# A change to a kernel

A Trainium2 kernel in Tile. Each change is traced through the code before it is run; then its result is given, and at the end why.

## The inputs

From the reference program:

~~~python
D_MODEL = 1024
BATCH = 1
SEQ = 256
DEPTH = 2
GRID_W = 64
CTX_LEN = 256
HEAD_DIM = 64
Q_BLOCK = 128
D_FF = 2816
N_MOD = 9
ROPE_BASE = 10000.0
EPS = 1e-6
NEG = -1e30
A_HEADS = 8
A_KV_HEADS = 2
A_WINDOW = 128
B_HEADS = 4
B_V_DIM = 2 * HEAD_DIM
C_HEADS = 8
C_Q_RANK = 768
C_KV_RANK = 256
C_NOPE = 64
C_ROPE = 32
C_V = 64
D_HEADS = 8
D_WIN_ROWS = 8
D_WIN_COLS = 16
N_EVEN = (DEPTH + 1) // 2
N_ODD = DEPTH // 2
AB_SPLITS = (A_HEADS * HEAD_DIM, B_HEADS * 2 * HEAD_DIM, A_KV_HEADS * HEAD_DIM, A_KV_HEADS * HEAD_DIM, B_HEADS * 2 * HEAD_DIM, B_HEADS * B_V_DIM)
AB_Q_WIDTH = AB_SPLITS[0] + AB_SPLITS[1]
AB_IN = sum(AB_SPLITS)
AB_OUT = A_HEADS * HEAD_DIM + B_HEADS * B_V_DIM
CD_SPLITS = (C_Q_RANK, D_HEADS * HEAD_DIM, C_KV_RANK + C_ROPE, D_HEADS * HEAD_DIM, D_HEADS * HEAD_DIM)
CD_Q_WIDTH = CD_SPLITS[0] + CD_SPLITS[1]
CD_IN = sum(CD_SPLITS)
CD_OUT = C_HEADS * C_V + D_HEADS * HEAD_DIM
NORM_EPS = 1e-6
D_FF_2 = 2752
A_HEADS_2 = 6
A_WIDTH = 384
def setup_inputs(seed=0):
    out = dict(first_inputs(seed))
    for name, value in second_inputs(seed + 1).items():
        if name != "x":
            out[name + "_2"] = value
    return out
def setup_inputs(seed=0):
    import zlib
    import numpy as np
    out = dict(_drawn_inputs(seed))
    spreads = {}
    factors = {'a_q_norm': 8.0,
     'a_k_norm': 8.0,
     'a_sink': 8.0,
     'b_q_norm': 4.565,
     'b_k_norm': 4.424,
     'b_lambda_q1': 6.615,
     'b_lambda_k1': 8.0,
     'b_lambda_q2': 5.075,
     'b_lambda_k2': 7.941,
     'c_q_a_norm': 8.0,
     'c_kv_a_norm': 5.801,
     'c_q_nope_norm': 8.0,
     'c_q_rope_norm': 8.0,
     'c_k_nope_norm': 8.0,
     'c_k_rope_norm': 8.0,
     'd_q_norm': 8.0,
     'd_k_norm': 8.0,
     'd_rpb': 3.79,
     'ffn1_norm_2': 2.958,
     'rwkv_k_k_2': 7.21,
     'rwkv_k_a_2': 4.365,
     'rwkv_ln_w_2': 5.464,
     'rwkv_ln_b_2': 8.0,
     'rwkv_vres_mu_2': 11.185,
     'rwkv_v0_2': 16.687,
     'dsa_kv_norm_2': 6.484,
     'ffn2_norm_2': 4.386,
     'final_norm_2': 7.886}
    for name, (base, spread) in spreads.items():
        noise = np.random.default_rng([zlib.crc32(name.encode()), seed]).standard_normal(out[name].shape)
        drawn = base * np.exp(spread * noise) if base else spread * noise
        out[name] = jnp.asarray(drawn.astype(out[name].dtype))
    for name, factor in factors.items():
        out[name] = (out[name] * factor).astype(out[name].dtype)
    return out
~~~

## The kernel

This version passes the check below. Parts that the changes do not touch are left out, as marked.

~~~python
import math
from contextlib import ExitStack
import numpy as np
import concourse.bass as bass
import concourse.tile as tile
from concourse import mybir
from concourse._compat import with_exitstack
from concourse.masks import make_identity
F32 = mybir.dt.float32
F32R = mybir.dt.float32r
I32 = mybir.dt.int32
AF = mybir.ActivationFunctionType
# ... lines 13 to 15 left out
P = 128
D = 1024
KT = D // P
S = 256
T2 = 2 * S
NF = 22
NH = NF // 2
CH = 2048
# ... lines 24 to 38 left out
TAKEN = -3.3e38
N_SLOT = 18
LANES = {"gi": 8, "gx": 4}
N_RKV = 9
BANKS = {"mm": 3, "pj": 2, "pr": 1, "ax": 2}
TURN = ("mm", "pj", "mm", "pr", "mm", "pj")
def offsets(spec):
    o, n = {}, 0
    for name, w in spec:
        o[name] = (n, n + w)
        n += w
    return o, n
ROW, ROW_N = {}, []
for spec in (ROW_SPEC[:9], ROW_SPEC[9:]):
    o, n = offsets(spec)
    ROW.update(o)
    ROW_N.append(n)
COL, COL_N = offsets(COL_SPEC)
CON, CON_N = offsets(CON_SPEC)
LAM0 = 0.8 - 0.6 * math.exp(-0.3 * 0)
class Net:
    def __init__(s, ctx, tc, a):
        s.tc, s.nc, s.a, s.ctx = tc, tc.nc, a, ctx
        nc = s.nc
        s.cst = ctx.enter_context(tc.tile_pool(name="cst", bufs=1))
        s.ps = ctx.enter_context(tc.tile_pool(name="ps", bufs=1, space=PSUM))
        s.ident = s.cst.tile([P, P], F32, name="ident")
        make_identity(nc, s.ident)
        s.ones = s.cst.tile([P, P], F32, name="ones")
        nc.vector.memset(s.ones, 1.0)
        s.side = []
        s.turn = 0
        s.sqa, s.rs, s.rcs = [None, None], [None, None], [None, None]
        s.epst = s.cst.tile([P, 1], F32, name="epst")
        nc.vector.memset(s.epst, EPS)
        s.epsg = s.cst.tile([P, 1], F32, name="epsg")
        nc.vector.memset(s.epsg, 64e-5)
        s.colt = s.cst.tile([P, COL_N], F32, name="colt")
        nc.sync.dma_start(s.colt, a["colc"])
        s.colh = s.cst.tile([P, COL_N], F32, name="colh")
# ... lines 79 to 85 stand in the diff
        s.nrm = ctx.enter_context(s.tc.tile_pool(name=name + "nrm", bufs=1))
        s.small = ctx.enter_context(s.tc.tile_pool(name=name + "small", bufs=4))
        s.hp = ctx.enter_context(s.tc.tile_pool(name=name, bufs=1))
    def bank(s, tag, n):
        return s.ps.tile([P, 512], F32, name=tag, tag=tag, bufs=BANKS[tag])[:, :n]
    def mm(s, n=512):
        s.turn = (s.turn + 1) % len(TURN)
        return s.bank(TURN[s.turn], n)
    def ax(s, n=512):
        return s.bank("ax", n)
    def raw(s, src, n):
        t = s.wraw.tile([P, CH], F32, name="wr", tag="wr")
        s.nc.sync.dma_start(t[:, :n], src)
        return t
    def chunk(s, src, n=CH, unit=P):
        t = s.raw(src, n)
        size = -(-n // unit // 4) * unit
        parts = []
        for a in range(0, n, size):
            m = min(size, n - a)
            h = s.wspl.tile([P, CH // 4], F32R, name="wh", tag="wh")
            l = s.wspl.tile([P, CH // 4], F32R, name="wl", tag="wl")
            s.split(h[:, :m], l[:, :m], t[:, a:a + m])
            parts.append((h, l))
        def w(a, m=P):
            i, a = a // size, a % size
            return tuple(v[:, a:a + m] for v in parts[i])
        return w
    def split(s, h, l, x):
        s.nc.scalar.activation(h, x, AF.Copy)
        s.nc.vector.tensor_tensor(l, x, h.bitcast(F32), OP.subtract)
    def mm3(s, out, l, r, start, stop):
        nc = s.nc
        (lh, ll), (rh, rl) = l, r
        nc.tensor.matmul(out, lh, rh, start=start, stop=False)
        nc.tensor.matmul(out, lh, rl, start=False, stop=False)
        nc.tensor.matmul(out, ll, rh, start=False, stop=stop)
    def sq_add(s, dt, u):
        nc = s.nc
        x = s.x[u][:, dt]
        if dt == 0:
            s.sqa[u] = (s.hp if u else s.cst).tile([P, S], F32, name=f"sqa{u}", tag=f"sqa{u}", bufs=1)
            nc.scalar.activation(s.sqa[u], x, AF.Square)
        else:
            t = s.nrm.tile([P, S], F32, name="sqt", tag="h1", bufs=3)
# ... lines 131 to 139 stand in the diff
        p = s.bank(tag, 2 * m) if tag else s.ax(2 * m)
        rhs = s.ones[:, 0:2] if heads == 1 else s.m_bones[:, 0:P:64]
        for t in range(m):
            nc.tensor.matmul(p[:, 2 * t:2 * t + 2], acc[:, t * P:(t + 1) * P], rhs, start=True, stop=True)
        r = s.small.tile([P, 8], F32, name="rc", tag=f"rc{tag}")[:, :2 * m] if out is None else out
        if floor is None:
            nc.scalar.activation(r, p, AF.Sqrt, bias=s.epst if eps == EPS else s.epsg, scale=1.0 / n)
        else:
            nc.scalar.activation(r, p, AF.Sqrt)
            nc.vector.tensor_scalar(r, r, floor, None, op0=OP.max)
        nc.vector.reciprocal(r, r)
        return r
    def rstd(s, acc, n, heads=1, tag=None, **kw):
        return s.spread(s.token_rstd(acc, n, heads, tag=tag, **kw), acc.shape[-1], heads, tag)
    def spread(s, r, T, heads=1, tag=None):
        nc = s.nc
        q = s.bank(tag, T) if tag else s.ax(T)
        w = P // heads
        for t in range(T // P):
            for h in range(heads):
                nc.tensor.matmul(q[h * w:(h + 1) * w, t * P:(t + 1) * P],
                                 r[:, 2 * t + h:2 * t + h + 1].to_broadcast([P, w]), s.ident,
                                 start=True, stop=True, tile_position=(0, h * w))
        return q
    def mod_setup(s):
        nc = s.nc
        s.cv = s.hp.tile([P, KT, 2], F32, name="cv")
        nc.sync.dma_start(s.cv, s.a["cT"])
        nc.scalar.activation(s.cv, s.cv, AF.Silu)
        s.bmod = s.hp.tile([P, 2, 72], F32, name="bmod")
        nc.sync.dma_start(s.bmod, s.a["bmodT"])
        s.mod = [s.hp.tile([P, 72, 2], F32, name=f"mod{l}") for l in range(2)]
    def mods(s, l, i):
        nc = s.nc
        pick = s.mp.tile([P, 2, 32], F32, name="pick", tag="pick")
        nc.gpsimd.memset(pick, 0.0)
        for u in range(2):
            nc.gpsimd.memset(pick[:, u, u:u + 1], 1.0)
        acc = [s.mp.tile([P, D], F32, name=f"macc{u}", tag=f"macc{u}") for u in range(2)]
        for k0 in range(0, KT, 2):
            w = s.mp.tile([P, CH], F32, name="wm", tag="wm", bufs=2).rearrange("p (k c) -> p k c", k=2)
            nc.sync.dma_start(w, s.a["w_mod"][l, k0 * P:(k0 + 2) * P, i * D:(i + 1) * D]
                              .rearrange("(k p) c -> p k c", p=P))
            for k in range(2):
                for u in range(2):
                    c = s.cv[:, k0 + k, u:u + 1]
                    for h in (slice(0, D // 2), slice(D // 2, D)):
                        if k0 + k == 0:
                            nc.scalar.activation(acc[u][:, h], w[:, k, h], AF.Copy, scale=c)
                        else:
                            nc.vector.scalar_tensor_tensor(acc[u][:, h], w[:, k, h], c, acc[u][:, h],
                                                           op0=OP.mult, op1=OP.add)
            if k0 + 2 < KT:
                yield
        p = s.ax(S)
        for u in range(2):
            for j in range(4):
                nc.tensor.matmul(p[32 * j:32 * j + 32], pick[:, u], acc[u][:, j * S:(j + 1) * S],
                                 start=(u == 0), stop=(u == 1), tile_position=(0, 32 * j))
        m = s.nrm.tile([P, 512], F32, name="mrow", tag="t1", bufs=2)[:, :S]
        nc.scalar.activation(m, p, AF.Copy)
        q = s.ax(S)
        for b in range(2):
            nc.tensor.transpose(q[:, b * P:(b + 1) * P], m[:, b * P:(b + 1) * P], s.ident)
        q = q.rearrange("p (b j m) -> p j b m", b=2, j=4)[:, :, :, 0:2]
        v = s.mod[l][:, 8 * i:8 * i + 8, :]
        b = s.bmod[:, l, 8 * i:8 * i + 8].rearrange("p (j b) -> p j b", b=2)
        nc.vector.tensor_tensor(v.rearrange("p (j b) m -> p j b m", b=2), q,
                                b[:, :, :, None].to_broadcast([P, 4, 2, 2]), OP.add)
        if i % 3 == 1:
            nc.vector.tensor_scalar(v, v, 1.0, None, op0=OP.add)
        if i in (2, 8):
            nc.vector.tensor_scalar(v, v, 0.5, None, op0=OP.mult)
        yield
    def tick(s):
        while s.side:
            try:
                next(s.side[0])
                return
            except StopIteration:
                s.side.pop(0)
    def drain(s):
        while s.side:
            s.tick()
    def mcol(s, l, i, dt, u):
# ... lines 225 to 231 stand in the diff
    def h_block(s, l, i, dt, u):
        nc = s.nc
        c = slice(u * S, (u + 1) * S)
        t = s.nrm.tile([P, S], F32, name="ht", tag="h1", bufs=3)
        sh, hh = s.mcol(l, i, dt, u), s.hh[:, dt, c]
        nc.vector.scalar_tensor_tensor(t, s.x[u][:, dt], s.mcol(l, i + 1, dt, u), s.rs[u], op0=OP.mult, op1=OP.mult)
        nc.scalar.activation(hh, t, AF.Identity, bias=sh)
        nc.vector.scalar_tensor_tensor(s.hl[:, dt, c], t, sh, hh.bitcast(F32), op0=OP.add, op1=OP.subtract)
    def start(s):
        nc = s.nc
        c32 = s.mp.tile([P, KT, 32], F32, name="c32")
        nc.gpsimd.memset(c32, 0.0)
        nc.gpsimd.tensor_copy(c32[:, :, 0:2], s.cv)
        gus = [(s.mm(), s.mm()), (s.mm(), s.mm()), (s.mm(), s.mm())]
        todo = []
        nc.sync.dma_start(s.x[0], s.a["xT"][0])
        with s.tc.tile_pool(name="st", bufs=1) as sp:
            for i in range(0, KT, 2):
                p = s.ax(P)
                for v in range(2):
                    w = sp.tile([P, KT, 2 * P], F32, name="ws", tag="ws", bufs=4)
                    c = v * D + i * P
                    nc.sync.dma_start(w, s.a["w_mod"][0, :, c:c + 2 * P].rearrange("(k p) c -> p k c", p=P))
                    for k in range(KT):
                        for j in range(2):
                            q = 64 * v + 32 * j
                            nc.tensor.matmul(p[q:q + 32], c32[:, k], w[:, k, j * P:(j + 1) * P],
                                             start=(k == 0), stop=(k == KT - 1), tile_position=(0, q))
                wr = sp.tile([P, 3, 2, 2 * P], F32, name="wg", tag="wg", bufs=3)
                for j in range(3):
                    nc.sync.dma_start(wr[:, j], s.a["f_gu"][0, j].rearrange("p (m c) -> p m c", m=2)[:, :, i * P:(i + 2) * P])
                m = s.nrm.tile([P, 512], F32, name="mrow", tag="t1", bufs=2)[:, :P]
                nc.scalar.activation(m, p, AF.Copy)
                q = s.ax(P)
                nc.tensor.transpose(q, m, s.ident)
                q = q.rearrange("p (v b m) -> p v b m", v=2, b=2)[:, :, :, 0:2]
                for v in range(2):
                    dt = slice(8 * v + i, 8 * v + i + 2)
                    nc.vector.scalar_tensor_tensor(s.mod[0][:, dt], q[:, v], float(v),
                                                   s.bmod[:, 0, dt, None].to_broadcast([P, 2, 2]), op0=OP.add, op1=OP.add)
                ws = []
                for u in range(2):
# ... lines 274 to 280 left out
                    if i == 0:
                        if u == 0:
                            ws = s.start_w(wr)
                        todo.append((i, ws, slice(u * S, (u + 1) * S)))
                    if i == 0 and u == 0:
                        s.start_gu(gus, *todo.pop(0))
                if i:
                    ws = s.start_w(wr)
                    todo.append((i, ws, slice(0, T2)))
                    s.start_gu(gus, *todo.pop(0))
            s.start_gu(gus, *todo.pop(0))
        return gus
    def start_w(s, wr):
        out = []
        for j in range(3):
            h, l = (s.wspl.tile([P, CH // 4], F32R, name=n, tag=n) for n in ("wh", "wl"))
            s.split(h, l, wr[:, j].rearrange("p m c -> p (m c)"))
            out.append((h, l))
        return out
    def start_gu(s, gus, i, ws, t):
        hh, hl = s.hh, s.hl
        for j, (h, l) in enumerate(ws):
            for m in range(2):
                for k in range(2):
                    c = slice((2 * m + k) * P, (2 * m + k + 1) * P)
                    s.mm3(gus[j][m][:, t], (h[:, c], l[:, c]), (hh[:, i + k, t], hl[:, i + k, t]),
                          i + k == 0 and t.start == 0, i + k == KT - 1)
    def ffn(s, gu, dn, units, upd, r=None, first=()):
        nc, tc, hh, hl = s.nc, s.tc, s.hh, s.hl
        T = units * S
        cols = [slice(0, T)]
        halves = [slice(u * S, (u + 1) * S) for u in range(units)]
        with tc.tile_pool(name="act", bufs=1) as ap:
            for half in range(2):
                acts = []
                for j in range(NH):
                    if r is not None and half * NH + j == NF - 1:
                        acts.append(s.half_act(ap, gu[NF - 1], r))
                        continue
                    if half == 0 and j < len(first):
                        g, u = first[j]
                    else:
                        w = s.chunk(gu[half * NH + j])
                        g, u = s.mm(T), s.mm(T)
                        for c in (halves if half + j == 0 else cols):
                            for m, o in ((0, g), (1, u)):
# ... lines 327 to 332 stand in the diff
                        nc.scalar.activation(sg, g, AF.Silu)
                        nc.vector.tensor_tensor(a, u, sg, OP.mult)
                    else:
                        nc.vector.tensor_tensor(a, g, r, OP.mult)
                        nc.scalar.activation(sg, a, AF.Silu)
                        t = ap.tile([P, T], F32, name="tv", tag="tv", bufs=2)
                        nc.vector.tensor_tensor(t, u, r, OP.mult)
                        nc.vector.tensor_tensor(a, t, sg, OP.mult)
                    ah = ap.tile([P, T], F32R, name="ah", tag="ah", bufs=NH + 1)
                    al = ap.tile([P, T], F32R, name="al", tag="al", bufs=NH + 1)
                    s.split(ah, al, a)
                    acts.append((ah, al))
                    if half or not first or j >= 5:
                        s.tick()
                split = half == 1 and units == 2
                for d0 in range(0, KT, 2):
                    ws = [s.chunk(dn[half, d0 + i], NH * P) for i in range(2)]
                    ps = [s.mm(T) for i in range(2)]
                    for c, i in ([(c, i) for c in halves for i in range(2)] if split and d0 == KT - 2
                                 else [(cols[0], i) for i in range(2)]):
                        for j, (ah, al) in enumerate(acts):
                            if al is None:
                                for n, v in enumerate(ws[i](j * P)):
                                    nc.tensor.matmul(ps[i][:, c], v, ah[:, c], start=False, stop=(n == 1))
                            else:
                                s.mm3(ps[i][:, c], ws[i](j * P), (ah[:, c], al[:, c]), j == 0, j == NH - 1)
                        for u in range(units):
                            if c.start <= u * S < c.stop:
                                upd(d0 + i, u, ps[i][:, u * S:(u + 1) * S], half == 1)
                    s.tick()
                    s.tick()
    def half_act(s, ap, gu, r):
        nc = s.nc
        w = s.chunk(gu[:, :KT * P], KT * P)
        p = s.mm(S)
        for k in range(KT):
            s.mm3(p, w(k * P), (s.hh[:, k, :S], s.hl[:, k, :S]), k == 0, k == KT - 1)
        a, sg, t = (ap.tile([P, S], F32, name=n, tag=n, bufs=2)[0:64] for n in ("av", "sg", "tv"))
        nc.vector.tensor_tensor(a, p[0:64], r[0:64], OP.mult)
        nc.scalar.activation(sg, a, AF.Silu)
# ... lines 373 to 375 left out
        nc.scalar.activation(ah[0:64], a, AF.Copy)
        nc.vector.tensor_tensor(ah[64:128], a, ah[0:64].bitcast(F32), OP.subtract)
        return ah, None
    def upd1(s, l, i):
        def f(dt, u, p, last):
            x = s.x[u][:, dt]
            s.nc.vector.scalar_tensor_tensor(x, p, s.mcol(l, i, dt, u), x, op0=OP.mult, op1=OP.add)
            if last:
                s.sq_add(dt, u)
                s.nxt(dt, u)
# ... lines 386 to 397 left out
    def head_norm(s, y, nh, d, gain, rope, t, w, out=None, bufs=2):
        nc = s.nc
        n = nh * d
        out = y.rearrange("p (h d) -> p h d", d=d) if out is None else out
# ... lines 402 to 409 left out
        if rope is None:
# ... lines 411 to 416 left out
        nc.vector.tensor_tensor(o3, y3, c[:, t, None, :].to_broadcast([P, nh, d]), OP.mult)
        f = d // 4
        y5 = y.rearrange("p (h a j i) -> p h a j i", a=2, j=2, i=f)
        r5 = r.rearrange("p (h a j i) -> p h a j i", a=2, j=2, i=f)
        s4 = sn[:, t].rearrange("p (a j i) -> p a j i", a=2, j=2)
        for j in range(2):
            nc.gpsimd.tensor_tensor(r5[:, :, :, j], y5[:, :, :, 1 - j],
                                    s4[:, None, :, j].to_broadcast([P, nh, 2, f]), OP.mult)
        nc.vector.tensor_tensor(out, o3, r3, OP.add)
        return y
    def rope_tables(s, tab, gain, d, name):
        nc = s.nc
        f = d // 4
        c = s.atc.tile([P, 2, d], F32, name=name + "c", tag=name + "c")
        sn = s.atc.tile([P, 2, d], F32, name=name + "s", tag=name + "s")
        nc.vector.tensor_tensor(c, tab[:, :, 0], gain[:, None, :].to_broadcast([P, 2, d]), OP.mult)
        t5 = tab[:, :, 1].rearrange("p t (a j i) -> p t a j i", a=2, j=2)
        s5 = sn.rearrange("p t (a j i) -> p t a j i", a=2, j=2)
        g4 = gain.rearrange("p (a j i) -> p a j i", a=2, j=2)
        for t in range(2):
            for j in range(2):
                nc.vector.tensor_tensor(s5[:, t, :, j], t5[:, t, :, j], g4[:, :, 1 - j], OP.mult)
        return c, sn
    def blocks_T(s, y, nb, tag="ax"):
        p = s.bank(tag, 512)
        for b in range(nb):
            s.nc.tensor.transpose(p[:, b * P:(b + 1) * P], y[:, b * P:(b + 1) * P], s.ident)
        return p[:, :nb * P].rearrange("p (b t) -> p b t", b=nb)
    def put_k(s, ke, ko, p, t):
        c = slice(t * P, (t + 1) * P)
        s.nc.scalar.activation(ke[0:64, :, c], p[0:64], AF.Copy)
        s.nc.vector.tensor_copy(ko[64:128, :, c], p[64:128])
    def zeroed(s, pool, nb, n, name):
        ke = pool.tile([P, nb, n], F32, name=name + "e", tag=name + "e")
        ko = pool.tile([P, nb, n], F32, name=name + "o", tag=name + "o")
        s.nc.gpsimd.memset(ke[64:128], 0.0)
        s.nc.gpsimd.memset(ko[0:64], 0.0)
        return ke, ko
    def in_proj(s, wd, groups, post, w):
        nc = s.nc
# ... lines 457 to 471 stand in the diff
        T = units * S
        halves = [slice(u * S, (u + 1) * S) for u in range(units)]
        for c in range(4):
            w = s.chunk(wd[c], CH, 256)
            ps = [s.mm(T) for j in range(2)]
            for t, j in ([(t, j) for t in halves for j in range(2)] if c == 3 else [(slice(0, T), j) for j in range(2)]):
                for k in range(KT):
                    s.mm3(ps[j][:, t], w(k * 256 + j * P), (yh[k][:, t], yl[k][:, t]), k == 0, k == KT - 1)
                for u in range(units):
                    if t.start <= u * S < t.stop:
                        upd(2 * c + j, u, ps[j][:, u * S:(u + 1) * S], True)
    def exps(s, w, ss, nm, scale=1.0):
        den = s.small.tile([P, 2], F32, name="den", tag="den")
        out = []
        for e, sc in enumerate(ss):
            n = sc.shape[-1]
            p = w.tile([P, 512], F32, name="pe", tag="pe", bufs=4)[:, :n]
            s.nc.scalar.activation(p, sc, AF.Exp, bias=nm[:, e:e + 1], scale=scale, accum_out=den[:, e:e + 1])
            out.append(p)
        return out, den
    def p_T(s, p, pt, t, eng):
        nk = p.shape[-1] // P
        b = s.blocks_T(p, nk)
        c = slice(t * P, (t + 1) * P)
        if eng == 0:
            s.nc.scalar.activation(pt[:, :nk, c], b, AF.Copy)
        else:
            s.nc.vector.tensor_copy(pt[:, :nk, c], b)
    def mix0(s, upd):
        nc, tc = s.nc, s.tc
        s.rw = 512
        with ExitStack() as cx:
            s.atc = cx.enter_context(tc.tile_pool(name="atc", bufs=1))
            k = s.atc
            s.rowt = k.tile([P, ROW_N[0]], F32, name="rowt")
            nc.sync.dma_start(s.rowt, s.a["row0"])
            tab = k.tile([P, 2, 2, 64], F32, name="ropeh")
            nc.sync.dma_start(tab, s.a["rope_head"])
            msk = k.tile([P, 2, P], F32, name="wmask")
            nc.sync.dma_start(msk, s.a["win_mask"])
# ... lines 512 to 537 left out
            with tc.tile_pool(name="inp", bufs=1) as w:
                def post(name, t, p):
                    n = p.shape[-1]
                    tt = t if t < 2 else None
                    if name == "bv":
                        nc.scalar.activation(vB[:, t], p, AF.Copy)
                        return
                    y = w.tile([P, 512], F32, name="yr", tag="yr", bufs=3)[:, :n]
                    nc.scalar.activation(y, p, AF.Copy)
# ... lines 547 to 552 left out
                    if name == "aq":
                        nc.scalar.activation(qA[:, :, c], b, AF.Copy)
                    elif name == "bq":
                        nc.scalar.activation(qB[:, :, c], b, AF.Copy)
# ... lines 557 to 564 left out
            with tc.tile_pool(name="att", bufs=1) as w:
# ... lines 566 to 601 left out
                for h in range(4):
                    for seg in range(2):
# ... lines 604 to 620 left out
                        p = s.ax(S)
                        for kk in range(nk):
                            nc.tensor.matmul(p, vB[:, k0 + kk, h * P:(h + 1) * P], pt[:, kk],
                                             start=(kk == 0), stop=(kk == nk - 1))
                        nc.scalar.activation(yb[:, h, seg * S:(seg + 1) * S], p, AF.Copy)
                for h in range(4):
                    sq = s.nrm.tile([P, T2], F32, name="ysq", tag="t1", bufs=2)
                    nc.scalar.activation(sq, yb[:, h], AF.Square)
                    r = s.rstd(sq, P)
                    nc.vector.scalar_tensor_tensor(yb[:, h], yb[:, h], gsub, r, op0=OP.mult, op1=OP.mult)
                    s.split(yh[:, 4 + h], yl[:, 4 + h], yb[:, h])
            s.out_proj(s.a["ab_out"], *([y[:, b] for b in range(KT)] for y in (yh, yl)), 2, upd)
    def mix1(s, upd):
        nc, tc, hh, hl = s.nc, s.tc, s.hh, s.hl
        s.rw = 256
        with ExitStack() as cx:
            s.atc = cx.enter_context(tc.tile_pool(name="atd", bufs=1))
            k = s.atc
            s.rowt = k.tile([P, ROW_N[1]], F32, name="rowt")
            nc.sync.dma_start(s.rowt, s.a["row1"])
            tab = k.tile([P, 2, 2, 32], F32, name="ropem")
            nc.sync.dma_start(tab, s.a["rope_mla"])
            rq = s.rope_tables(tab, s.row("c_q_rope_norm"), 32, "rcq")
            rk = s.rope_tables(tab, s.row("c_k_rope_norm"), 32, "rck")
            gd = k.tile([P, 64], F32, name="gd")
            nc.vector.tensor_scalar(gd, s.row("d_q_norm"), 0.125, None, op0=OP.mult)
            qC = k.tile([P, 8, S], F32, name="qC")
            kC = k.tile([P, 8, T2], F32, name="kC")
            vC = k.tile([P, 4, 512], F32, name="vC")
            qDe, qDo = s.zeroed(k, 4, S, "qD")
            kD = k.tile([P, 4, T2], F32, name="kD")
            vD = k.tile([P, 4, 512], F32, name="vD")
            krt = k.tile([P, 4, 32], F32, name="krt")
            def latent(w, c0, nb, T, gain):
                lh = w.tile([P, nb, T], F32R, name="lh")
                ll = w.tile([P, nb, T], F32R, name="ll")
                acc = s.nrm.tile([P, T], F32, name="lacc", tag="t1", bufs=2)
                for b in range(nb):
                    if b % 2 == 0:
                        wc = s.chunk(s.a["cd_t"][c0 + b // 2])
# ... lines 661 to 666 stand in the diff
                    if b == 0:
                        nc.scalar.activation(acc, p, AF.Square)
                    else:
                        t = s.nrm.tile([P, T], F32, name="lsq", tag="t1", bufs=2)
                        nc.scalar.activation(t, p, AF.Square)
                        nc.vector.tensor_tensor(acc, acc, t, OP.add)
                rc = w.tile([P, 2 * T // P], F32, name="rc")
                return lh, ll, s.token_rstd(acc, nb * P, out=rc)
            def put96(src, dst, t):
                c = slice(t * P, (t + 1) * P)
                for g in range(2):
                    p = s.ax()
                    for h in range(4):
                        nc.tensor.transpose(p[:96, h * P:(h + 1) * P], src[:, 4 * g + h, :], s.ident)
                    nc.scalar.activation(dst[:96, 4 * g:4 * g + 4, c],
                                         p[:96].rearrange("p (h t) -> p h t", h=4), AF.Copy)
            def raw_y(w, p, bufs=2, scale=1.0):
                y = w.tile([P, 512], F32, name="yr", tag="yr", bufs=bufs)[:, :p.shape[-1]]
                nc.scalar.activation(y, p, AF.Copy, scale=scale)
                return y
            with tc.tile_pool(name="inq", bufs=1) as w:
                lh, ll, rc = latent(w, 0, 6, S, "c_q_a_norm")
                pn = [s.mm(512) for t in range(2)]
                for g in range(2):
                    wc = s.chunk(s.a["c_uq"][g], 1536, 512)
                    for kk in range(3):
                        for t in range(2):
                            tt = slice(t * P, (t + 1) * P)
                            s.mm3(pn[t], (lh[:, 3 * g + kk, tt], ll[:, 3 * g + kk, tt]), wc(kk * 512, 512),
                                  g + kk == 0, g == 1 and kk == 2)
                wc = s.chunk(s.a["c_uq"][2], 1536, 256)
                for t in range(2):
                    tt = slice(t * P, (t + 1) * P)
                    q96 = w.tile([P, 8, 96], F32, name="q96", tag="q96", bufs=1)
                    y = raw_y(w, pn[t], 2, rc[:, 2 * t:2 * t + 1])
                    s.head_norm(y, 8, 64, s.row("c_q_nope_norm"), None, t, w, q96[:, :, 0:64], 1)
                    pr = s.mm(256)
                    for kk in range(6):
                        s.mm3(pr, (lh[:, kk, tt], ll[:, kk, tt]), wc(kk * 256, 256), kk == 0, kk == 5)
                    y = raw_y(w, pr, 2, rc[:, 2 * t:2 * t + 1])
                    s.head_norm(y, 8, 32, None, rq, t, w, q96[:, :, 64:96], 1)
                    put96(q96, qC, t)
            with tc.tile_pool(name="ind", bufs=1) as w:
                def post(name, t, p):
                    if name == "d2":
                        nc.scalar.activation(vD[:, t, 128:512], p, AF.Copy)
# ... lines 713 to 726 left out
                    elif name == "d1":
                        nc.scalar.activation(kD[:, :, c], s.blocks_T(dkt[t].rearrange("p h d -> p (h d)"), 4), AF.Copy)
# ... lines 729 to 732 left out
            with tc.tile_pool(name="ink", bufs=1) as w:
                lh, ll, rc = latent(w, 3, 2, T2, "c_kv_a_norm")
                wc = s.chunk(s.a["c_ukv"])
                for t in range(4):
                    tt = slice(t * P, (t + 1) * P)
                    pk, pv = s.mm(), s.mm()
                    for kk in range(2):
                        s.mm3(pk, (lh[:, kk, tt], ll[:, kk, tt]), wc(kk * 1024, 512), kk == 0, kk == 1)
                        s.mm3(pv, (lh[:, kk, tt], ll[:, kk, tt]), wc(kk * 1024 + 512, 512), kk == 0, kk == 1)
                    y = raw_y(w, pk, 2, rc[:, 2 * t:2 * t + 1])
                    nc.vector.tensor_scalar(vC[:, t], pv, rc[:, 2 * t:2 * t + 1], None, op0=OP.mult)
                    k96 = w.tile([P, 8, 96], F32, name="k96", tag="k96", bufs=1)
                    s.head_norm(y, 8, 64, s.row("c_k_nope_norm"), None, t, w, k96[:, :, 0:64], 1)
                    nc.gpsimd.tensor_copy(k96[:, :, 64:96], krt[:, t, None, :].to_broadcast([P, 8, 32]))
                    put96(k96, kC, t)
            yh, yl = s.hh, s.hl
            with tc.tile_pool(name="atu", bufs=1) as w:
                for j in range(8):
                    mla = j < 4
                    yp = s.ax(S)
                    pts = [w.tile([P, 4, S], F32, name=f"ptt{e}", tag=f"ptt{e}", bufs=2) for e in range(2)]
                    if not mla:
                        bias = [w.tile([P, 2, S], F32, name=f"bia{e}", tag="bia", bufs=2) for e in range(2)]
                        for e in range(2):
                            nc.sync.dma_start(bias[e], s.a["d_bias"][2 * (j - 4) + e])
                    for t in range(2):
                        tt = slice(t * P, (t + 1) * P)
                        sc, nm = [], s.small.tile([P, 2], F32, name="nm", tag="nm")
                        for e in range(2):
                            p = s.mm()
                            if mla:
                                nc.tensor.matmul(p, qC[:96, 2 * j + e, tt], kC[:96, 2 * j + e, :], start=True, stop=True)
                            else:
                                nc.tensor.matmul(p, (qDe, qDo)[e][:, j - 4, tt], kD[:, j - 4, :], start=True, stop=True)
                                nc.vector.tensor_tensor(p[:, :S], p[:, :S], bias[e][:, t], OP.add)
                            nc.vector.tensor_reduce(nm[:, e:e + 1], p, AX.X, OP.max, negate=True)
                            sc.append(p)
                        scale = 96 ** -0.5 if mla else 1.0
                        if mla:
                            nc.vector.tensor_scalar(nm, nm, scale, None, op0=OP.mult)
                        pe, den = s.exps(w, sc, nm, scale)
                        nc.vector.reciprocal(den, den)
                        for e in range(2):
                            nc.vector.tensor_scalar(pe[e], pe[e], den[:, e:e + 1], None, op0=OP.mult)
                            s.p_T(pe[e], pts[e], t, 0)
                    v = vC if mla else vD
                    for e in range(2):
                        r = slice(64 * e, 64 * e + 64)
                        c = slice((2 * (j % 4) + e) * 64, (2 * (j % 4) + e) * 64 + 64)
                        for kk in range(4):
                            nc.tensor.matmul(yp[r], v[:, kk, c], pts[e][:, kk], start=(kk == 0), stop=(kk == 3),
                                             tile_position=(0, 64 * e))
                    s.split(yh[:, j, :S], yl[:, j, :S], yp)
# ... lines 786 to 791 stand in the diff
        return f
    def upd2(s, scale):
        def f(dt, u, p, last):
            x = s.x[0][:, dt]
            s.nc.vector.scalar_tensor_tensor(x, p, scale, x, op0=OP.mult, op1=OP.add)
            if last:
                s.sq_add(dt, 0)
                if s.nxt:
                    s.nxt(dt, 0)
        return f
    def bones(s, rhs, tag="ax"):
        p = s.bank(tag, S)
        s.nc.tensor.matmul(p, s.m_bones, rhs, start=True, stop=True)
        return p
    def mix2(s, l, upd):
        nc, tc, hh, hl = s.nc, s.tc, s.hh[:, :, :S], s.hl[:, :, :S]
        V = nc.vector
        with ExitStack() as cx:
            k = cx.enter_context(tc.tile_pool(name="mxc", bufs=1))
            con = k.tile([P, CON_A], F32, name="con")
            sm = k.tile([P, 1536], F32, name="sm")
            def cn(n):
                a, b = CON[n]
                return con[:, a:b]
            s.m_bones = cn("bones")
            r = s.rs[0]
            rc = s.rcs[0]
            state = {}
            def blk(i):
                if i % 2 == 0:
                    state["w"] = s.chunk(s.a["w_in_t"][l, i // 2])
                p = s.bank("pj", S)
                for kk in range(KT):
                    s.mm3(p, state["w"]((i % 2 * KT + kk) * P), (hh[:, kk], hl[:, kk]), kk == 0, kk == KT - 1)
                return p
            def one(name, bufs=1):
                return k.tile([P, S], F32, name=name, tag=name, bufs=bufs)
            def lerp(p, mu, out):
                nmu = s.small.tile([P, 1], F32, name="nmu", tag="nmu")
                V.tensor_scalar(nmu, mu, -1.0, 1.0, op0=OP.mult, op1=OP.add)
# ... lines 832 to 835 left out
                nc.scalar.activation(d, t[:, 1:], AF.Copy, scale=nmu)
# ... lines 837 to 865 left out
            V.scalar_tensor_tensor(ct, ct, s.col(f"kv_norm{l}"), s.rstd(sq, P, tag="mm"), op0=OP.mult, op1=OP.mult)
            ck = k.tile([P, 2, P], F32, name="ck")
            nc.scalar.activation(ck, s.blocks_T(ct, 2, "mm"), AF.Copy)
# ... lines 869 to 871 left out
            for t in range(2):
                nk = (t + 1) * P
                tt = slice(t * P, (t + 1) * P)
                sc = tmp("sc", "gi")[:, :nk]
                for h in range(8):
                    p = s.bank("mm", nk)
                    nc.tensor.matmul(p, iq[:, h // 2, tt], (ike, iko)[h % 2][:, 0, :nk], start=True, stop=True)
# ... lines 879 to 884 left out
                V.tensor_tensor(sc[:, tt], sc[:, tt], cn("far"), OP.add)
# ... lines 886 to 891 left out
                V.tensor_tensor(bi[:, tt], bi[:, tt], cn("far"), OP.min)
# ... lines 893 to 900 left out
            for j in range(3):
                op_ = s.bank("mm", S)
                for e in range(2):
# ... lines 904 to 907 left out
                    nc.scalar.activation(ql, p, AF.Copy, scale=0.125)
# ... lines 909 to 920 left out
                    for t in range(2):
                        V.tensor_scalar(pe[t], pe[t], den[:, t:t + 1], None, op0=OP.mult)
                        b = s.blocks_T(pe[t], t + 1, "mm")
                        for m in range(t + 1):
                            nc.scalar.activation(pt[m][:, t * P:(t + 1) * P], b[:, m], AF.Copy)
# ... lines 926 to 931 left out
                    nc.scalar.activation(lat, po, AF.Copy)
# ... lines 933 to 960 left out
            wc = s.chunk(s.a["w_in_v"][l], CH, 256)
            for t in range(2):
                p = s.bank("pj", S)
                tt = slice(t * P, (t + 1) * P)
                for kk in range(KT):
                    s.mm3(p, (hh[:, kk, tt], hl[:, kk, tt]), wc(kk * 256, 256), kk == 0, kk == KT - 1)
                V.tensor_scalar(vr[:, t], p, rc[:, 2 * t:2 * t + 1], None, op0=OP.mult)
            dec = k.tile([P, 4 * S], F32, name="dec", tag="iq")
            nc.sync.dma_start(dec, s.a["con2"][:, slice(*CON["dec"])])
            for b in range(2):
# ... lines 971 to 990 left out
                V.tensor_tensor(yr, yr, s.rstd(sq, 64, 2, tag="mm"), OP.mult)
                s.split(oh[6 + b], ol[6 + b], yr)
            s.out_proj(s.a["w_out2"][l], oh, ol, 1, upd)
    def rwkv(s, l, pr, x, la, iwmv, w2, v2, cn, w, oh, ol):
# ... lines 995 to 1002 left out
        def t1(name, bufs=1):
# ... lines 1004 to 1014 left out
        def turn(name, x):
# ... lines 1016 to 1019 left out
            for c in range(2):
                for h, rr in enumerate(rows):
                    v, i = o[rr, c:4:2], p[64 * c:64 * c + 64, :, h]
                    nc.scalar.activation(v, i, AF.Copy)
# ... lines 1024 to 1043 left out
        at = t1("at")
        s.sigmoid(at, p, s.colhalf(f"a0{l}", pr))
# ... lines 1046 to 1063 left out
        V.scalar_tensor_tensor(kk, kt, s.col(f"k_k{l}", pr), s.rstd(sq, 1, 2, tag="pr", floor=1e-12),
                               op0=OP.mult, op1=OP.mult)
        t = t1("tmp")
        V.tensor_scalar(t, at, -1.0, s.col(f"k_a{l}", pr), op0=OP.add, op1=OP.mult)
        V.scalar_tensor_tensor(kt, t, 1.0, kt, op0=OP.add, op1=OP.mult)
        nc.gpsimd.tensor_tensor(at, at, di, OP.mult)
# ... lines 1070 to 1076 left out
        V.tensor_tensor(db, nat(kk), nat(at), OP.mult)
        lab = u("lab")
        nc.scalar.activation(lab, prod(db, da), AF.Copy)
# ... lines 1080 to 1084 left out
        nc.scalar.activation(X, prod(lak, vs), AF.Copy)
# ... lines 1086 to 1091 left out
        for m in range(1, 6):
# ... lines 1093 to 1095 left out
            nc.scalar.activation(z, prod(nm, tN), AF.Copy)
# ... lines 1097 to 1103 left out
        nc.scalar.activation(w1, prod(as_, tT), AF.Copy)
# ... lines 1105 to 1112 left out
        for c in range(4):
# ... lines 1114 to 1118 left out
            nc.scalar.activation(U, p, AF.Copy)
# ... lines 1120 to 1142 left out
        V.scalar_tensor_tensor(yT, yT, s.col(f"ln_w{l}", pr), s.rstd(sq, 64, 2, tag="ax", eps=64e-5),
# ... lines 1144 to 1147 left out
    def finish(s, out):
        nc = s.nc
        r = s.rs[0]
        for t in range(2):
            o = s.wraw.tile([P, CH], F32, name="wr", tag="wr")[:, :D]
            tt = slice(t * P, (t + 1) * P)
            for g in range(2):
                p = s.ax()
                for b in range(4):
                    dt = 4 * g + b
                    f = s.nrm.tile([P, P], F32, name="ff", tag="h1", bufs=3)
                    nc.vector.scalar_tensor_tensor(f, s.x[0][:, dt, tt], s.col("final_norm", dt), r[:, tt],
                                                   op0=OP.mult, op1=OP.mult)
                    nc.tensor.transpose(p[:, b * P:(b + 1) * P], f, s.ident)
                nc.scalar.activation(o[:, g * 512:(g + 1) * 512], p, AF.Copy)
            nc.sync.dma_start(out[tt], o)
@with_exitstack
def tile_net(ctx, tc, a):
    s = Net(ctx, tc, a)
    nc = s.nc
    s.x = [s.cst.tile([P, KT, S], F32, name="xx"), None]
    with ExitStack() as cx:
# ... lines 1170 to 1172 left out
        for l in range(2):
            fg, fd = a["f_gu"], a["f_dn"]
            with tc.tile_pool(name="mods1", bufs=1) as s.mp:
                gus = () if l else s.start()
                s.side = [] if l else [s.mods(0, n) for n in range(2, 9)]
                s.nxt = s.mod_h(l, 3)
                s.ffn(fg[l], fd[l], 2, s.upd1(l, 2), None, gus)
            s.nxt = s.mod_h(l, 6)
# ... lines 1181 to 1185 left out
            s.nxt = s.gain_h("ffn1_norm", 0) if l else s.mod_h(1, 0)
            with tc.tile_pool(name="mods2", bufs=1) as s.mp:
                s.ffn(fg[2 + l], fd[2 + l], 2 - l, s.upd1(l, 8))
            assert not s.side
    with ExitStack() as cx:
        s.block(cx, "b2", 3, 6)
        s.vfirst = s.hp.tile([P, 3, S], F32, name="vfirst")
        for l in range(2):
            s.nxt = s.gain_h("mix_norm", l)
            s.ffn(a["g_gu"][l], a["g_dn"][l], 1, s.upd2(0.5), s.rs[0])
            s.nxt = s.gain_h("ffn2_norm", l)
            s.mix2(l, s.upd2(1.0))
            s.nxt = None if l else s.gain_h("ffn1_norm", 1)
            s.ffn(a["g_gu"][2 + l], a["g_dn"][2 + l], 1, s.upd2(0.5), s.rs[0])
# ... lines 1200 to 1253 left out
def host_w_in(w, mv):
    r = np.arange
    z = w.shape[1] + 16
    w = np.concatenate([w, np.zeros((D, 16), w.dtype) if mv is None else mv, np.zeros((D, 1), w.dtype)], 1)
# ... lines 1258 to 1363 left out
def kernel(**inputs):
# ... lines 1365 to 1369 left out
    a["out"] = nc.dram_tensor("out_0_dram", (S, D), F32, kind="ExternalOutput").ap()
# ... lines 1371 to 1373 left out
    return r.results[0]["out_0_dram"].reshape(1, S, D)
~~~

## The check

Each version is built for the chip and then run in the instruction-level simulator with its race detector on. The run must end, and the outputs must be finite and agree with the reference within bounds. A version can fail by a data race, a semaphore race, a deadlock, NaN or inf, wrong values, a read of memory that it has not written, or a refusal by the build. The simulator fills memory that was never written with NaN and refuses most reads of bytes that still belong to an earlier tile. Tile gives a tile its slot at its first write; tiles of one tag take their slots in the order in which the code first writes them, while other ready work may be reordered; a deadlock over slots is found when the kernel is built.

## Change 1, to the kernel above

~~~diff
--- before.py
+++ after.py
@@ -79,7 +79,7 @@
         nc.vector.tensor_scalar(s.colh, s.colt, 0.5, None, op0=OP.mult)
         s.hh = s.cst.tile([P, KT, T2], F32R, name="hh")
         s.hl = s.cst.tile([P, KT, T2], F32R, name="hl")
-        s.nxt = None
+        s.nxt, s.late = None, None
     def block(s, ctx, name, n_raw, n_spl):
         s.wraw = ctx.enter_context(s.tc.tile_pool(name=name + "raw", bufs=n_raw))
         s.wspl = ctx.enter_context(s.tc.tile_pool(name=name + "spl", bufs=n_spl))
@@ -131,9 +131,21 @@
             nc.scalar.activation(t, x, AF.Square)
             nc.vector.tensor_tensor(s.sqa[u], s.sqa[u], t, OP.add)
         if dt == KT - 1:
-            s.rs[u] = s.cst.tile([P, S], F32, name=f"rs{u}", tag=f"rs{u}", bufs=1)
-            s.rcs[u] = s.cst.tile([P, 4], F32, name=f"rc{u}", tag=f"rc{u}", bufs=1)
-            nc.scalar.activation(s.rs[u], s.rstd(s.sqa[u], D, out=s.rcs[u]), AF.Copy)
+            nxt = s.nxt
+            if u and nxt:
+                s.late = lambda: s.norm(u, nxt)
+            else:
+                s.norm(u, nxt)
+    def norm(s, u, nxt):
+        s.rs[u] = s.cst.tile([P, S], F32, name=f"rs{u}", tag=f"rs{u}", bufs=1)
+        s.rcs[u] = s.cst.tile([P, 4], F32, name=f"rc{u}", tag=f"rc{u}", bufs=1)
+        s.nc.scalar.activation(s.rs[u], s.rstd(s.sqa[u], D, out=s.rcs[u]), AF.Copy)
+        if nxt:
+            nxt(None, u)
+    def run_late(s):
+        if s.late:
+            s.late()
+            s.late = None
     def token_rstd(s, acc, n, heads=1, eps=EPS, out=None, tag=None, floor=None):
         nc = s.nc
         m = acc.shape[-1] // P
@@ -225,7 +237,7 @@
         return s.mod[l][:, 8 * i + dt, u:u + 1]
     def mod_h(s, l, i):
         def f(dt, u):
-            if dt == KT - 1:
+            if dt is None:
                 for d in range(KT):
                     s.h_block(l, i, d, u)
         return f
@@ -327,6 +339,7 @@
                                 for k in range(KT):
                                     s.mm3(o[:, c], w((m * KT + k) * P), (hh[:, k, c], hl[:, k, c]),
                                           k == 0, k == KT - 1)
+                            s.run_late()
                     sg = ap.tile([P, T], F32, name="sg", tag="sg", bufs=2)
                     a = ap.tile([P, T], F32, name="av", tag="av", bufs=2)
                     if r is None:
@@ -457,15 +470,23 @@
         at = 0
         for name, n, tiles in groups:
             ps = {t: s.mm(n) for t in tiles}
-            for hc in range(2):
-                m = 4 * n
-                wc = s.chunk(wd[:, at:at + m], m, n)
-                at += m
+            m = 4 * n
+            def part(hc, wc, tiles):
                 for k in range(4):
                     kk = 4 * hc + k
                     for t in tiles:
                         c = slice(t * P, (t + 1) * P)
                         s.mm3(ps[t], (s.hh[:, kk, c], s.hl[:, kk, c]), wc(k * n, n), kk == 0, kk == KT - 1)
+            if s.late:
+                ws = [s.chunk(wd[:, at + hc * m:at + (hc + 1) * m], m, n) for hc in range(2)]
+                for tt in (tiles[:2], tiles[2:]):
+                    for hc in range(2):
+                        part(hc, ws[hc], tt)
+                    s.run_late()
+            else:
+                for hc in range(2):
+                    part(hc, s.chunk(wd[:, at + hc * m:at + (hc + 1) * m], m, n), tiles)
+            at += 2 * m
             for t in tiles:
                 post(name, t, ps[t])
     def out_proj(s, wd, yh, yl, units, upd):
@@ -661,6 +682,8 @@
                     p = s.mm(T)
                     for kk in range(KT):
                         s.mm3(p, wc((b % 2 * KT + kk) * P), (hh[:, kk, :T], hl[:, kk, :T]), kk == 0, kk == KT - 1)
+                    if b == 2:
+                        s.run_late()
                     g = s.col(gain, b)
                     nc.scalar.activation(lh[:, b], p, AF.Copy, scale=g)
                     nc.vector.scalar_tensor_tensor(ll[:, b], p, g, lh[:, b].bitcast(F32), op0=OP.mult, op1=OP.subtract)
@@ -786,6 +809,8 @@
             s.out_proj(s.a["cd_out"], *([y[:, b] for b in range(KT)] for y in (yh, yl)), 1, upd)
     def gain_h(s, name, l):
         def f(dt, u):
+            if dt is None:
+                return
             x, g, hh = s.x[0][:, dt], s.col(f"{name}{l}", dt), s.hh[:, dt, :S]
             s.nc.scalar.activation(hh, x, AF.Copy, scale=g)
             s.nc.vector.scalar_tensor_tensor(s.hl[:, dt, :S], x, g, hh.bitcast(F32), op0=OP.mult, op1=OP.subtract)
~~~

### Trace

**Step 1. The hunks.**
- `__init__`: adds `s.late = None`.
- `sq_add`: at `dt == KT - 1` the norm moves into `norm(u, nxt)`, run at once or stored in `s.late`. Buffers: `rs{u}`, `rc{u}`, `sqa{u}`, two "ax" banks. `run_late` runs the closure and clears it.
- `mod_h`: writes `hh`/`hl` on `dt is None` instead of `dt == KT - 1`.
- `ffn`: `s.run_late()` inside `for c`, after both `m` passes.
- `in_proj`: `part`; with late work pending, two chunks are held and tiles are split `[:2]`, `[2:]`. Tags "wr", "wh", "wl", four `ps` banks.
- `latent`: `run_late` at `b == 2`.
- `gain_h`: returns on `dt is None`.

**Step 2. Which calls become late?**
`if u and nxt` needs u = 1 and a set `s.nxt`. `s.start()` runs before `s.nxt = s.mod_h(l, 3)`, so on l = 0 `s.nxt` is still None; if the omitted lines of `start` use `sq_add`, they take `s.norm(u, None)`, which skips `nxt`. In the second block `upd2` passes u = 0 only.
Late closures therefore come from four places: the first ffn of l = 0, `out_proj` of `mix0`, the second ffn of l = 0, and the first ffn of l = 1. `mix1` calls `out_proj` with units 1, and the last ffn of l = 1 has `2 - l` = 1 unit. No closure is pending when the first block's pools close, so `sqa1` in `s.hp` is alive at each late read.

**Step 3. Can the closure pick up the wrong `nxt` or u?**
`s.nxt = s.mod_h(1, 0)` is set after `mix0`, before `ffn` runs the late work. The lambda holds the local `nxt = s.nxt` taken inside `sq_add`, and u is that call's parameter. The stored function is `mod_h(0, 6)`, as required.

**Step 4. Is h still written exactly once for u = 0?**
At dt = 7, `sq_add(7, 0)` calls `norm(0, nxt)`, which sets `s.rs[0]` and calls `nxt(None, 0)`, giving eight `h_block` calls. Then `upd1` calls `s.nxt(7, 0)`, for which `if dt is None` is false. For `gain_h` the reverse holds: None returns and dt = 0..7 each write. `h_block` reads `s.rs[u]`, assigned on the first line of `norm`.

**Step 5. The ffn consumer.**
Second ffn of l = 0: `first` is empty, so half 0, j = 0 takes `s.chunk` and `halves`. Trip c = 0:256 does g for k = 0..7, then u for k = 0..7, reading `hh[:, k, 0:256]`. `run_late` then writes `hh[:, d, 256:512]` for d = 0..7, and trip c = 256:512 reads them. Tile sees the writes before the reads in code order and adds the semaphores.

Does restarting at k = 0 in the second half harm the first half? The Trainium skill's PSUM page says a first matmul clears written-bits over the whole bank on its quadrants, not data. The first half's sums are complete, and nothing adds to them later, so they stay. The norm's own matmuls go to "ax" banks, separate tiles from g and u.

Has `x[1]` changed in between? `upd` first runs after all eleven j of half 0; late work ran at j = 0. The l = 1 ffn behaves alike: `gus = ()`. The only ffn with a non-empty `first` is entered with `s.late` None. In the units 1 case the call does nothing.

**Step 6. The in_proj consumer.**
First group of `mix0`, four tiles assumed: `tiles[:2]` = 0, 1. Trip one: hc 0, k = 0..3, kk = 0..3, start at kk = 0; hc 1, kk = 4..7, stop at 7. Columns are 0:256, all from u = 0. `run_late` writes 256:512. Trip two does tiles 2, 3 with kk = 0..7. The second `run_late` finds None. Each tile has its own bank, so no two groups share written-bits. The group list lies in omitted lines; a first group whose leading two tiles were not 0 and 1 would matter, but nothing printed says so.

Weight offsets: before, `at` advanced by m per hc; now slices are `at + hc * m` and `at += 2 * m`. Same bytes.

**Step 7. Can the two held chunks deadlock?**
`chunk(…, 4n, n)` gives size n and four parts, so `ws` needs eight "wh" and eight "wl" tiles. The first block's `n_spl` is in omitted lines. Suppose it were 6: wh tile 7 waits for tile 1, whose last reader is the tiles 2, 3 matmul at hc 0, k = 0. That matmul needs tile 1 and the late h columns. The late norm needs `sqa1`, "ax", `rs1` and "h1" slots, none of which depend on wh tile 7. The accumulation into `ps[2]` does not depend on `ps[0]`. No cycle exists: the hc 1 work of trip one is simply not ready, and other ready work may be moved ahead of it. The ffn down phase with `split` holds eight parts of two chunks across two halves in this same block, which makes fewer than eight slots less likely still.

"wr" tiles are freed once split. The four `ps` banks come from six ("mm" 3, "pj" 2, "pr" 1) and are first written in order 0, 1, 2, 3.

**Step 8. The mix1 consumer.**
The first `latent` has nb = 6 and T = 256, reading `hh[:, kk, :256]` only. At b = 2 the late norm writes columns 256:512. "t1" holds `acc` and `lsq`; the norm uses "h1" and, with `out` given, no "small" tile. The readers of all 512 columns, `in_proj` under "ind" and the second `latent` with T2, come later. In that second call nb = 2, so b never reaches 2, and `s.late` is None anyway.

**Step 9. Reuse of hh, modulations and single-buffer tiles.**
After `mix0`'s `out_proj`, late writes to columns 256:512 follow the last half's matmuls in code order. Modulation columns are read later than before and after at least as many `tick` calls, so a value ready earlier is still ready. `sqa1`, `rs1` and `rc1` are each consumed before the next phase's dt = 0 or norm allocates again, since the late call precedes any `upd` of that phase. The norm's operands and engines are unchanged; there is no new kind of instruction.

**Step 10. Weighing.**
No step ended in a fault. The riskiest new access is the read of `hh[:, :, 256:512]` by the consumers after deferral; it is closed by `s.run_late()` between the two halves in `ffn`, between `tiles[:2]` and `tiles[2:]`, and at `b == 2` before any T2 reader. The residual doubt is the unseen group order and slot count. The forecast is that the version passes.

Verdict before the run: it passes the check (chance of passing: 92 in 100).

### Result

The version passed the check.

## Why change 1 passed

A near version read memory that it had not written, or went out of bounds:

~~~text
RuntimeError: Attempt to read data for sbuf tensor mod1_100 (id: 18) accessed memory that's uninitialized
~~~

From that version to this one:

~~~diff
--- before.py
+++ after.py
@@ -132,14 +132,15 @@
             nc.vector.tensor_tensor(s.sqa[u], s.sqa[u], t, OP.add)
         if dt == KT - 1:
-            if u and s.nxt:
-                s.late = lambda: s.norm(u)
+            nxt = s.nxt
+            if u and nxt:
+                s.late = lambda: s.norm(u, nxt)
             else:
-                s.norm(u)
-    def norm(s, u):
+                s.norm(u, nxt)
+    def norm(s, u, nxt):
         s.rs[u] = s.cst.tile([P, S], F32, name=f"rs{u}", tag=f"rs{u}", bufs=1)
         s.rcs[u] = s.cst.tile([P, 4], F32, name=f"rc{u}", tag=f"rc{u}", bufs=1)
         s.nc.scalar.activation(s.rs[u], s.rstd(s.sqa[u], D, out=s.rcs[u]), AF.Copy)
-        if s.nxt:
-            s.nxt(None, u)
+        if nxt:
+            nxt(None, u)
     def run_late(s):
         if s.late:
~~~

The rule comes from the code and the message: deferred work must use the follow-up that was current when it was deferred. It could most easily have broken across a reassignment of `s.nxt`.

At l = 0, `out_proj` of `mix0` defers the u = 1 norm while `s.nxt` is `mod_h(0, 6)`. Before the second ffn the driver sets `s.nxt` to `s.mod_h(1, 0)`, and that ffn then calls `s.run_late()` after the first half of j = 0. Here `nxt = s.nxt` and `lambda: s.norm(u, nxt)` keep the old function, so `h_block` reads `mod[0]`.

The near version's `norm(s, u)` looked up `s.nxt` when it ran. At that call it would get `mod_h(1, 0)` and read layer 1's columns. The message names tensor `mod1_100` as uninitialized, which matches the tile `mod1`. The call site is likely this ffn, the earliest of the late calls that would read `mod1` in this way; the message itself names no instruction. The lines that schedule layer 1's `mods` are left out; the message shows that those bytes were unwritten.

The same late lookup in `in_proj` would have taken `mod_h(0, 6)` where `mod_h(0, 3)` was due. Its effect alone is not run.

The remaining order holds: `s.run_late()` stands before the first read of columns 256:512 in each consumer printed, for `in_proj` on the premise that its left-out first group begins with tiles 0 and 1.

On a chip. No chip run of this version is shown, and a pass in the simulator leaves that open.

The trace in hindsight. Step 3 decided it: it asked whether the closure could pick up the wrong follow-up and closed that with the captured local `nxt`, exactly where the near version broke. Step 6 rested on the left-out group list, step 7 on the left-out slot count of the first block, and step 2 on left-out lines of `start`. The pass settles for the simulator that the build finds no slot deadlock with two held chunks and that the group order gives right values; whether that block has step 7's supposed six slots is not printed.

To carry over. When work is deferred into a closure, check each attribute it reads at call time against every reassignment between the deferral and the call, and follow which buffer the newer value would make it read.
